# A change to a kernel

A Trainium2 kernel in raw Bass. Each change is traced through the code before it is run; then its result is given, and at the end why.

## The inputs

From the reference program:

~~~python
D_MODEL = 1024
BATCH = 1
SEQ = 1024
DEPTH = 1
GRID_W = 64
CTX_LEN = 256
MLSTM_HEADS = 4
MLSTM_DH = 128
MLSTM_W = MLSTM_HEADS * MLSTM_DH
MLSTM_CHUNK = 64
QK_CONV = 3
N_GATES = 4 * MLSTM_HEADS
ATTN_HEADS = 8
KV_HEADS = 2
ATTN_DH = 64
ATTN_W = ATTN_HEADS * ATTN_DH
KV_W = KV_HEADS * ATTN_DH
GQA_GROUP = ATTN_HEADS // KV_HEADS
WINDOW = 128
ATTN_BLOCK = 128
ROPE_BASE = 10000.0
ROPE_AXIS_PAIRS = ATTN_DH // 4
MIX_W = MLSTM_W + ATTN_W
IN_SPLITS = (2 * MLSTM_W, 3 * MLSTM_W, 4 * MLSTM_W, 4 * MLSTM_W + N_GATES,
             4 * MLSTM_W + N_GATES + ATTN_W, 4 * MLSTM_W + N_GATES + ATTN_W + KV_W)
IN_COLS = 4 * MLSTM_W + N_GATES + ATTN_W + 2 * KV_W
D_FF = 2816
FFN_CONV = 3
EPS = 1e-6
POOL_WINDOWS = (2, 4, 8, 16)
POOL_GROUP = D_MODEL // 8
POOL_WIDTH = len(POOL_WINDOWS) * POOL_GROUP
DIL_PAIRS = ((128, 1), (512, 4), (2048, 16))
DIL_HEADS_PER_GROUP = 4
DIL_HEADS = len(DIL_PAIRS) * DIL_HEADS_PER_GROUP
DIL_HEAD_DIM = 64
REL_BUCKETS = 32
def setup_inputs(seed=0):
    out = dict(first_inputs(seed))
    for name, value in second_inputs(seed + 1).items():
        if name != "x":
            out[name + "_2"] = value
    return out
def setup_inputs(seed=0):
    import zlib
    import numpy as np
    out = dict(_drawn_inputs(seed))
    spreads = {}
    factors = {'ctx': 2.746,
     'norm_mix': 8.0,
     'norm_ffn': 7.132,
     'qk_conv_b': 64.0,
     'mlstm_norm': 8.0,
     'attn_sink': 8.0,
     'ffn_conv_b': 8.0,
     'attn_norm_g_2': 4.157,
     'pool_scale_2': 6.547,
     's5_a_re_2': 64.0,
     's5_a_im_2': 28.352,
     's5_log_dt_2': 30.144,
     's5_b_re_2': 40.448,
     's5_b_im_2': 39.688,
     's5_c_re_2': 40.776,
     's5_c_im_2': 39.776,
     'ffn_norm_g_2': 13.094,
     'final_norm_g_2': 8.019,
     'rel_bias_2': 3.092}
    for name, (base, spread) in spreads.items():
        noise = np.random.default_rng([zlib.crc32(name.encode()), seed]).standard_normal(out[name].shape)
        drawn = base * np.exp(spread * noise) if base else spread * noise
        out[name] = jnp.asarray(drawn.astype(out[name].dtype))
    for name, factor in factors.items():
        out[name] = (out[name] * factor).astype(out[name].dtype)
    return out
~~~

## The kernel

This version passes the check below. Parts that the changes do not touch are left out, as marked.

~~~python
from contextlib import ExitStack
import numpy as np
import concourse.bass as bass
from concourse import mybir
F32 = mybir.dt.float32
F32R = mybir.dt.float32r
ALU = mybir.AluOpType
ACT = mybir.ActivationFunctionType
AX = mybir.AxisListType
P = 128
D = 1024
DK = D // P
T = 1024
TC = 256
TA = T + TC
NB = T // P
# ... lines 17 to 35 left out
        self.sem, self.base = sem, 0
class Chain:
    def __init__(self, sem):
        self.sem, self.eng, self.base, self.n = sem, None, 0, 0
# ... lines 40 to 61 left out
        self.ps = ctx.enter_context(nc.psum_tensor("ps", [P, 8, BANK], F32))
# ... lines 63 to 70 left out
    def sem(self, name):
        sem = self.nc.alloc_semaphore(name=name)
        if not self.lasting:
            self.stage_sems.append(sem)
        return sem
# ... lines 76 to 79 left out
    def sb(self, name, shape, ctx=None, dtype=F32):
        self.names[name] = self.names.get(name, 0) + 1
        if self.names[name] > 1:
            name = f"{name}_{self.names[name]}"
        return (ctx or self.ctx).enter_context(self.nc.sbuf_tensor(name, shape, dtype))
# ... lines 85 to 189 left out
def build(nc, io):
    with ExitStack() as ctx:
# ... lines 192 to 196 left out
        ident, ones = c.sb("ident", [P, P]), c.sb("ones", [P, P])
# ... lines 198 to 204 left out
        x_saved = nc.dram_tensor("x_saved0", (P, DK, T), F32, kind="Internal").ap()
        mix_saved = nc.dram_tensor("mix_saved", (P, DK, T), F32, kind="Internal").ap()
        with ExitStack() as s1:
# ... lines 208 to 218 left out
            with ExitStack() as s2:
                mixT = mlstm(c, io, gates, ahead, late, xT, ident, mix_saved, ada, x_saved, s2)
# ... lines 221 to 241 left out
def opening(c, io, xT, ident, ones, ada, gains, gainx, h, h_hi, h_lo, x_saved, s5):
# ... lines 243 to 246 left out
    with ExitStack() as tmp:
# ... lines 248 to 265 left out
        vec_loaded, vec_turned, vec_ready, sc_ready, cleared, picked, dt_ready = (
            c.sem("op_" + n) for n in ("vec_loaded", "vec_turned", "vec", "sc", "cleared", "picked", "dt"))
        row_loaded, saved, wa_loaded = ([c.sem(f"op_{n}{s}") for s in range(count)] for n, count in (("rows", 4), ("saved", 2), ("wa", 5)))
        rooted, inverted, raw_turned, raw_dve, raw_act, n_turned, n_dve, n_act, squared = (
            c.sem("op_" + n) for n in ("root", "inverse", "raw", "raw_dve", "raw_act", "n", "n_dve", "n_act", "squared"))
# ... lines 271 to 285 left out
        with nc.Block() as block:
# ... lines 287 to 327 left out
            def _(pe):
# ... lines 329 to 354 left out
                def turn(g):
                    pe.wait_ge(row_copied, g + 1)
                    if g == 0:
                        pe.wait_ge(picked, 1)
                        pe.wait_ge(vec_ready, 1)
                    if g == EARLY:
                        pe.wait_ge(ada_early, 1)
                    for m in range(WC // P):
                        last = nc.tensor.matmul(acc[:, (WC // P) * g + m, :], ada_rows[:, g % 2, m * P:(m + 1) * P], pick[:, :], start=True, stop=True)
                    last.then_inc(turned, 1)
                def mod(g):
                    if g:
                        turn(g - 1)
                    else:
                        pe.wait_ge(sc_ready, 1)
# ... lines 370 to 389 left out
            def _(dve):
# ... lines 391 to 394 left out
                def constants():
# ... lines 396 to 398 left out
                    nc.vector.tensor_copy(vec_rows[32:48, 2, :].rearrange("q (g s) -> q g s", g=2),
                                          dt_rows[32:48, :].unsqueeze(2).to_broadcast([16, 2, 64])).then_inc(dt_ready, 1)
# ... lines 401 to 404 left out
                def inverse(b):
                    dve.wait_ge(rooted, b + 1)
                    step(nc.vector.reciprocal(rs[:, b:b + 1], ss[:, b:b + 1]))
                    if b >= 2:
                        dve.wait_ge(n_turned, b - 1)
                    nc.vector.tensor_scalar(diag[:, b % 2, :], ident[:, :], rs[:, b:b + 1], None, ALU.mult).then_inc(inverted, 1)
# ... lines 411 to 431 left out
                for b in range(LAST):
# ... lines 433 to 439 left out
                    if b < NBA:
                        inverse(b)
# ... lines 442 to 452 left out
            def _(act):
# ... lines 454 to 463 left out
                def conditioned():
                    act.wait_ge(vec_ready, 1)
                    act.wait_ge(cleared, 1)
                    nc.scalar.activation(sc[:, :, 0:2], c.vec[:, 0, 48:64].rearrange("p (j k) -> p k j", j=2), ACT.Silu).then_inc(sc_ready, 1)
# ... lines 468 to 510 left out
                for b in range(NBA, LAST):
                    for i in range(2):
                        mod_row(2 * b + i)
                        for k in range(4 * (b - NBA) + 2 * i, 4 * (b - NBA) + 2 * i + 2):
                            if k >= 2:
                                modulate(k, 0, T, 0)
                            modulate(k, T, TC, 1)
# ... lines 518 to 543 left out
class TileStream:
    def __init__(self, c, name, jobs, hi, lo, bank, bufs, per=3):
        self.per, self.products = per, 3 * DK // per
        self.c, self.jobs, self.hi, self.lo, self.bank = c, jobs, hi, lo, bank
# ... lines 548 to 554 left out
        for i, (loads, chunks, put, turn) in enumerate(jobs):
# ... lines 556 to 624 left out
    def pe(self, pe):
        nc, ps = self.c.nc, self.c.ps
        for slot in range(self.slots):
# ... lines 628 to 641 left out
            if j == self.per - 1 and q - 1 in self.turn_no:
                self.turn(pe, q - 1)
            yield
    def turn(self, pe, q):
        i, ci, at, size = self.chunks[q]
        bank, ident, stage, place = self.jobs[i][3]
        pe.wait_ge(self.emptied[q % 2], q // 2 + 1)
        if self.turn_no[q]:
            pe.wait_ge(self.taken, self.turn_no[q])
        for b in range(size // P):
            last = self.c.nc.tensor.transpose(self.c.ps[:, bank, b * P:(b + 1) * P], stage[:, at + b * P:at + (b + 1) * P], ident[:, :])
        last.then_inc(self.turned, 1)
# ... lines 654 to 686 left out
def attention(c, io, h_hi, h_lo, scratch, ident, mix_saved, bufs, gates):
    nc = c.nc
    w_in = io["w_in"][0].rearrange("(k p) n -> p k n", p=P)
    with ExitStack() as tmp:
        flat = scratch[:, :, :].rearrange("p k t -> p (k t)")
        qT = flat[:, 0:4 * T].rearrange("p (g t) -> p g t", g=4)
        kT = flat[:, 4 * T:4 * T + 2 * TA].rearrange("p (g t) -> p g t", g=KVH)
        va = flat[:, 4 * T + 2 * TA:4 * T + 3 * TA].rearrange("p (b e) -> p b e", e=P)
        mixT = c.sb("mixT", [P, DK, T], tmp)
        W = 3 * P
        stage = c.sb("stage", [P, TA], tmp)
        rope, swap = c.sb("rope", [P, 2, T], tmp), c.sb("swap", [P, P], tmp)
        mask, sink = c.sb("band", [P, W], tmp), c.sb("sink", [P, AH], tmp)
# ... lines 700 to 713 stand in the diff
            def put(eng, ci, at, size, acc):
                if m:
                    eng.wait_ge(roped, m)
                if m == 1:
                    eng.wait_ge(st_.turned, 3)
                if m == 0 and ci == 2:
                    c.act.on(nc.scalar)(nc.scalar.mul(kT[0:64, 0, T:TA], acc[0:64], 0.125))
                    return nc.scalar.mul(kT[64:128, 1, T:TA], acc[64:128], 0.125)
                dst = stage[:, at:at + size]
                return eng.tensor_copy(dst, acc) if eng is nc.vector else eng.copy(dst, acc)
# ... lines 724 to 728 left out
        def values_take(eng, b, n, acc):
            return eng.tensor_copy(va[:, b:b + n, :], acc) if eng is nc.vector else eng.copy(va[:, b:b + n, :], acc)
        def gate_put(m):
            def put(eng, ci, at, size, acc):
                dst = mixT[:, m, at:at + size]
# ... lines 734 to 757 left out
        def side_pe(pe):
            def rotate(m):
# ... lines 760 to 764 left out
                if units_before(m):
                    pe.wait_ge(band_read, units_before(m))
# ... lines 767 to 769 left out
            def scores(u):
# ... lines 771 to 775 left out
                if u:
                    pe.wait_ge(band_read, u)
                    pe.wait_ge(ctx_read, u)
                if u >= 2:
                    pe.wait_ge(t_c0, u - 1)
                if u >= 3:
                    pe.wait_ge(y_out, u - 2)
# ... lines 783 to 786 left out
                for h, r in enumerate(part):
                    last = nc.tensor.matmul(c.ps[:, C + h, 0:TC], q[h], kT[r, g // 2, T:TA], start=True, stop=True)
                last.then_inc(sc_ready, 1)
            def tile_at(x):
                return (TR + x // 4, (x % 4) * P) if x < 8 else (C, TC + (x - 8) * P)
            def turn(u):
                lo, hi, off = band(units[u][0])
                nk = (hi - lo) // P + 2
                pe.wait_ge(exp_ready, u + 1)
                if u:
                    pe.wait_ge(t_dve, u)
                    pe.wait_ge(t_act, u)
                if u == 0:
                    st_.wait_job(pe, 1)
                    pe.wait_ge(st_.taken, 3)
                if u + 1 < N:
                    pe.wait_ge(ctx_read, u + 2)
                for x in range(2 * nk):
                    bank, at = tile_at(x)
                    last = nc.tensor.transpose(c.ps[:, bank, at:at + P], lg[:, u % 2, x // nk, (x % nk) * P:(x % nk + 1) * P], ident[:, :])
                last.then_inc(t_ready, 1)
            def outputs(u):
                n, g = units[u]
                lo, hi, off = band(n)
                nk = (hi - lo) // P + 2
                pe.wait_ge(t_dve, u + 1)
                pe.wait_ge(t_act, u + 1)
                if u + 2 < N:
# ... lines 815 to 831 stand in the diff
                elif kind == "s" and u < N:
# ... lines 833 to 843 stand in the diff
            def rotate(m):
                dve.wait_ge(swapped, m + 1)
                sw = c.ps[:, A:A + 2, :].rearrange("p b t -> p (b t)")
                for lo, hi, dst, s in ([(0, P, qT[:, m - 1, :], 1.0)] if m else
                                       [(0, 64, kT[0:64, 0, 0:T], 0.125), (64, P, kT[64:128, 1, 0:T], 0.125)]):
                    step(nc.vector.scalar_tensor_tensor(dst, sw[lo:hi, :], s, rope[lo:hi, 1, :], ALU.mult, ALU.mult))
                    step(nc.vector.scalar_tensor_tensor(stage[lo:hi, 0:T], stage[lo:hi, 0:T], s, rope[lo:hi, 0, :], ALU.mult, ALU.mult))
                    step(nc.vector.tensor_tensor(dst, dst, stage[lo:hi, 0:T], ALU.add))
                dve.nop().then_inc(roped, 1)
            def top(u):
# ... lines 854 to 858 left out
                dve.wait_ge(sc_ready, u + 1)
                if u >= 2:
                    dve.wait_ge(t_ready, u - 1)
                step(nc.vector.tensor_tensor(lg[:, s, :, 0:bw], c.ps[:, A:A + 2, 0:bw],
                                             mask[:, off:off + bw].unsqueeze(1).to_broadcast([P, 2, bw]), ALU.add))
                dve.nop().then_inc(band_read, 1)
                step(nc.vector.tensor_copy(lg[:, s, :, bw + TC], sink[:, 2 * g:2 * g + 2]))
                dve.wait_ge(ctx_read, u + 1)
                step(nc.vector.tensor_reduce(st[:, u % 4, 0, :], lg[:, s, :, 0:bw + TC + 1], AX.X, ALU.max))
                step(nc.vector.tensor_scalar(st[:, u % 4, 0, :], st[:, u % 4, 0, :], -1.0, None, ALU.mult))
                dve.nop().then_inc(max_ready, 1)
            def turned(u):
                dve.wait_ge(t_ready, u + 1)
# ... lines 872 to 886 stand in the diff
                elif kind == "s" and u < N:
                    top(u)
# ... lines 889 to 894 stand in the diff
            step = c.act.on(act)
            def context(u):
                lo, hi, off = band(units[u][0])
                bw, s = hi - lo, u % 2
                act.wait_ge(sc_ready, u + 1)
                if u >= 2:
                    act.wait_ge(t_ready, u - 1)
                nc.scalar.copy(lg[:, s, :, bw:bw + TC], c.ps[:, C:C + 2, 0:TC]).then_inc(ctx_read, 1)
            def exps(u):
                lo, hi, off = band(units[u][0])
# ... lines 905 to 911 stand in the diff
                last.then_inc(exp_ready, 1)
            def turned(u):
                nk = (band(units[u][0])[1] - band(units[u][0])[0]) // P + 2
                act.wait_ge(t_ready, u + 1)
                if u >= 2:
                    act.wait_ge(pv_ready, u - 1)
                to = pt[:, u % 2].rearrange("p h x q -> p (h x q)")
                if nk == 5:
                    nc.scalar.copy(to[:, 2 * BANK:2 * BANK + 2 * P], c.ps[:, C, TC:TC + 2 * P]).then_inc(t_c0, 1)
# ... lines 921 to 930 stand in the diff
                nc.scalar.activation(mixT[:, 2 * x:2 * x + 2, :], mixT[:, 2 * x:2 * x + 2, :], ACT.Sigmoid).then_inc(gated, 1)
            for kind, u in plan:
                if kind == "s":
                    if u < N:
                        context(u)
                    if u == 0:
                        exps(0)
                elif kind == "o":
                    if u + 2 < N:
# ... lines 940 to 946 stand in the diff
                        gate(GATED[u])
                yield
            gate(1)
        def side_sp(sp):
            for kind, u in plan:
                if kind == "rope" and u == 0:
                    sp.dma_start(swap[:, :], io["k_swap"]).then_inc(consts, 16)
                    sp.dma_start(rope[:, :, :], io["k_rope"]).then_inc(consts, 16)
                    sp.dma_start(mask[:, :], io["k_band"]).then_inc(consts, 16)
                    sp.dma_start(sink[:, :], bass.AP(io["attn_sink"].tensor, 0, [[0, P], [1, AH]])).then_inc(consts, 16)
                if kind == "rope" and u == 1:
# ... lines 958 to 961 left out
                if kind == "t" and u and u % NB == 0:
                    g = u // NB - 1
                    sp.wait_ge(y_out, NB * (g + 1))
                    sp.dma_start(mix_saved[:, 4 + g, :], mixT[:, 4 + g, :]).then_inc(mix_stored, 16)
                yield
            for x in range(2):
                sp.wait_ge(gated, x + 1)
                for m in (2 * x, 2 * x + 1):
                    sp.dma_start(mix_saved[:, m, :], mixT[:, m, :]).then_inc(mix_stored, 16)
        first = [0, 1] + order[1:order.index(1)] + order[order.index(1) + 1:]
        with nc.Block() as block:
            @block.sync
            def _(sp):
# ... lines 975 to 978 left out
                sp.wait_ge(mix_stored, 16 * 8)
# ... lines 980 to 998 left out
def mlstm(c, io, st, ahead, late, xT, ident, mix_saved, ada, x_saved, s2):
    nc = c.nc
    R = 32 + MH
# ... lines 1002 to 1012 left out
    with ExitStack() as tmp:
        PADW = TA + 3
        pad = c.sb("pad", [P, PADW], tmp)
        li, lf, C = (c.sb("gate_" + n, [R, TA], tmp) for n in ("i", "f", "c"))
        gb = c.sb("gb", [R, 2], tmp)
        zero = c.sb("zero", [R, P], tmp)
        small = c.sb("small", [R, 4, NBA], tmp)
        fall = c.sb("fall", [R, NBA], tmp)
# ... lines 1021 to 1024 left out
        def gate_put(eng, ci, at, size, acc):
            eng.wait_ge(cleared, 2)
            chain = c.dve.on(eng) if eng is nc.vector else c.act.on(eng)
            for x, (d, dst) in enumerate(((0, li), (0, lf), (1, li), (1, lf))):
                if ci == 2:
                    to = slice(0, TC)
                elif d:
                    to = slice(TA - at - size, TA - at)
                else:
                    to = slice(TC + at, TC + at + size)
# ... lines 1035 to 1063 left out
        st.jobs[0][2] = gate_put
# ... lines 1065 to 1095 left out
        spans = [(slice(T, TA), slice(0, TC)), (slice(0, T), slice(TC, TA))]
        natural = ((slice(T, TA), slice(0, TC)), (slice(0, T), slice(TC, TA)))
        def gates_dve(dve):
# ... lines 1099 to 1108 left out
            step(nc.vector.scalar_tensor_tensor(lf[:, :], lf[:, :], 0.0, C[:, :], ALU.min, ALU.subtract))
# ... lines 1110 to 1118 left out
            for b in range(NBA):
                cut = slice(b * P, (b + 1) * P)
                step(nc.vector.tensor_tensor_scan(C[:, cut], zero[:, :], li[:, cut], NEG, ALU.add, ALU.max))
# ... lines 1122 to 1125 left out
            step(nc.vector.tensor_tensor(small[:, 1, :], blk(C)[:, :, P - 1], small[:, 0, :], ALU.add))
# ... lines 1127 to 1131 left out
            before = small[:, 2, 1:NBA - 1].unsqueeze(2).to_broadcast([R, NB, P])
            step(nc.vector.tensor_tensor(blk(C)[:, 2:NBA, :], blk(C)[:, 2:NBA, :], before, ALU.max))
            yield
            step(nc.vector.tensor_tensor(lf[:, TC:TA], lf[:, TC:TA], C[:, TC:TA], ALU.add))
            yield
            for d in range(2):
                step(nc.vector.tensor_scalar(flat[64 + 32 * d:64 + 32 * d + MH, at + TA + 1:at + TA + 1 + T], rev(lf[rows_of(d), TC:TA], d), -1.0, 88.0, ALU.mult, ALU.min))
                yield
            step(nc.vector.tensor_tensor(blk(lf)[:, 2:NBA, :], before, blk(C)[:, 2:NBA, :], ALU.subtract))
            yield
            for d in range(2):
                step(nc.vector.tensor_copy(carry[rows_of(d), :], rev(lf[rows_of(d), TC:TA], d)))
                yield
                step(nc.vector.tensor_scalar(negC[rows_of(d), :], rev(C[rows_of(d), TC:TA], d), -1.0, None, ALU.mult))
# ... lines 1146 to 1153 left out
            step(nc.vector.tensor_tensor(blk(li), blk(li), small[:, 1, :].unsqueeze(2).to_broadcast([R, NBA, P]), ALU.add))
            yield
            for d in range(2):
                for nat_s, proc_s in natural:
                    step(nc.vector.tensor_copy(C[rows_of(d), nat_s], rev(li[rows_of(d), proc_s], d)))
# ... lines 1159 to 1170 left out
        def gates_act(act):
            step = c.act.on(act)
            act.wait_ge(soft_wanted, 1)
            step(nc.scalar.activation(C[:, :], lf[:, :], ACT.Abs))
            step(nc.scalar.activation(C[:, :], C[:, :], ACT.Exp, scale=-1.0))
            step(nc.scalar.activation(C[:, :], C[:, :], ACT.Ln, bias=1.0))
# ... lines 1177 to 1192 left out
        def gates_pe(pe):
# ... lines 1194 to 1203 left out
            for b in range(NBA):
                for w, src in enumerate((lf, C)):
# ... lines 1206 to 1245 left out
    mixT = mlstm_chunks(c, late, qkT, v, negC, carry, keyw, floor, decay, sel, c.vec[:, 0, 116:120], ident, mix_saved)
# ... lines 1247 to 1254 left out
    def __init__(self, load, split, bank, early, vector=None):
        self.load, self.split, self.bank, self.early, self.vector = load, split, bank, early, vector
# ... lines 1257 to 1278 left out
def product_norm(c, name, w, k_tiles, src, x, gate, first, bufs, h, gain, shift=None, outer=None, save=None, other=None, ahead=None, in_place=False, kept=None, lead=None, follow=None):
    nc = c.nc
    K, R, DEFER = k_tiles, 5, 4
# ... lines 1282 to 1356 left out
    def scalar(act):
        step = c.act.on(act)
# ... lines 1359 to 1364 left out
        def inverse(half):
            mean = c.ps[:, late[-1] if half == 0 else mean_bank, :]
            act.wait_ge(mean_ready, half + 1)
            if half == 0:
                act.wait_ge(added, 1)
            else:
                act.wait_ge(squared, 2 * DK)
            nc.scalar.activation(r1(half), mean, ACT.Ln, scale=1.0 / D, bias=c.eps[:, 0:1]).then_inc(mean_read, 1)
            act.wait_ge(mean_read, (half + 1) if outer is None else 3 * half + 1)
            if outer is not None:
                step(nc.scalar.activation(root(half), r1(half), ACT.Exp, scale=-1.0))
                act.nop().then_inc(mean_read, 1)
            nc.scalar.activation(r1(half), r1(half), ACT.Exp, scale=-0.5).then_inc(r_ready, 1)
            if outer is not None:
                act.wait_ge(mean_read, 3 * half + 3)
                step(nc.scalar.activation(r12(half), root(half), ACT.Ln, scale=1.0 / D, bias=c.eps[:, 0:1]))
                act.wait_ge(r_ready, 2 * half + 1)
                nc.scalar.activation(r12(half), r12(half), ACT.Exp, scale=-0.5).then_inc(r_ready, 1)
# ... lines 1383 to 1408 left out
    def vector(dve):
        step = c.dve.on(dve)
# ... lines 1411 to 1438 left out
        def inverse(half):
            if outer is None:
                dve.wait_ge(r_ready, half + 1)
                return
            dve.wait_ge(mean_ready, half + 1)
            dve.wait_ge(mean_read, 3 * half + 2)
            nc.vector.tensor_tensor(root(half), c.ps[:, late[0] if half == 0 else mean_bank + 1, :], root(half), ALU.mult).then_inc(mean_read, 1)
            dve.wait_ge(r_ready, 2 * half + 2)
            step(nc.vector.tensor_tensor(r12(half), r12(half), r1(half), ALU.mult))
# ... lines 1448 to 1498 left out
        step = c.pool.on(pool)
# ... lines 1500 to 1577 left out
def seven_down(c, name, w, x, gate, first, h, gain, outer, save, ahead, kept, lead):
    nc = c.nc
    KH, R, S, H, DONE = FK // 2, 5, 4, DK // 2, 2
    N = 7 * KH
# ... lines 1582 to 1587 left out
    lo = put("lo", [P, R, 2, BANK], F32R, H_AT + 4 * S * BANK + 8 * R * BANK)
# ... lines 1589 to 1601 left out
    bank = lambda q, j: c.ps[:, (ODD if q % 2 else EVEN)[j], :]
# ... lines 1603 to 1654 left out
    def scalar(act):
        step = c.act.on(act)
# ... lines 1657 to 1660 left out
        def inverse(half):
            mean = bank(half, 0)
            act.wait_ge(mean_ready, half + 1)
            nc.scalar.activation(r1(half), mean, ACT.Ln, scale=1.0 / D, bias=c.eps[:, 0:1]).then_inc(mean_read, 1)
            act.wait_ge(mean_read, (half + 1) if outer is None else 3 * half + 1)
            if outer is not None:
                step(nc.scalar.activation(root(half), r1(half), ACT.Exp, scale=-1.0))
                act.nop().then_inc(mean_read, 1)
            nc.scalar.activation(r1(half), r1(half), ACT.Exp, scale=-0.5).then_inc(r_ready, 1)
            if outer is not None:
                act.wait_ge(mean_read, 3 * half + 3)
                step(nc.scalar.activation(r12(half), root(half), ACT.Ln, scale=1.0 / D, bias=c.eps[:, 0:1]))
                act.wait_ge(r_ready, 2 * half + 1)
                nc.scalar.activation(r12(half), r12(half), ACT.Exp, scale=-0.5).then_inc(r_ready, 1)
# ... lines 1675 to 1710 left out
    def vector(dve):
        step = c.dve.on(dve)
# ... lines 1713 to 1735 left out
        def inverse(half):
            if outer is None:
                dve.wait_ge(r_ready, half + 1)
                return
            dve.wait_ge(mean_ready, half + 1)
            dve.wait_ge(mean_read, 3 * half + 2)
            nc.vector.tensor_tensor(root(half), bank(half, 1), root(half), ALU.mult).then_inc(mean_read, 1)
            dve.wait_ge(r_ready, 2 * half + 2)
            step(nc.vector.tensor_tensor(r12(half), r12(half), r1(half), ALU.mult))
# ... lines 1745 to 1844 left out
        step = c.pool.on(pool)
# ... lines 1846 to 1908 left out
def seven_products(c, io, name, w, h, plain, shift, spots, kept, taps, follow):
    nc = c.nc
    ring_at, free_at = spots
    RING, N, H = 8, 7, DK // 2
# ... lines 1913 to 1932 left out
    READ = {1: 1, 2: 4, 3: 6, 4: 2, 5: 5, 6: 7}
    order = [(0, 0), (0, 1), (1, 0), (1, 1)] + [(t, i) for t in range(FK) for i in range(2 if t < 2 else 0, N)]
    place = {step: e for e, step in enumerate(order)}
    stored, sums_stored = ([c.sem(f"{name}_{n}{s}") for s in range(2)] for n in ("stored", "sums_stored"))
# ... lines 1937 to 1958 left out
    def store(sp, t):
        sp.wait_ge(out_made, t + 1)
        if t % 2:
            sp.dma_start(kept[:, t // 2, 1:3, :], out[:, 1, :].rearrange("p (s n) -> p s n", s=2)).then_inc(stored[1], 16)
        else:
            sp.dma_start(kept[:, t // 2, 0, :], out[:, 0, LEFT]).then_inc(stored[0], 16)
# ... lines 1965 to 1968 left out
    def sums_of_pair(dve, pair):
# ... lines 1970 to 1980 left out
        dve.wait_ge(stored[0], 16 * (pair + 1))
# ... lines 1982 to 2011 left out
    def lead_load(sp, u):
# ... lines 2013 to 2020 left out
        elif u == 14:
            for sem in stored + sums_stored:
# ... lines 2023 to 2040 left out
    def multiply(dve, t):
        dve.wait_ge(act_made, t + 1)
        if t >= 2:
            dve.wait_ge((stored if t % 2 else sums_stored)[1], 16 * (t // 2))
# ... lines 2045 to 2211 left out
def mlstm_chunks(c, late, qkT, v, negC, carry, keyw, floor, decay, sel, mgain, ident, saved):
# ... lines 2213 to 2216 left out
    units = [(d, j, (NB + j, NB + 1 - j)[d] if j < 2 else (j - 2, NBA - 1 - j)[d]) for j in range(NBA) for d in range(2)]
    N = len(units)
# ... lines 2219 to 2224 left out
    with ExitStack() as tmp:
        ktok, hsum, mask, sq = carve(late[:, 0], [NBA * 512, NB * 512, 2 * P, 512])
        mixT = carve(late[:, 1], [DK * T])[0].rearrange("p (k t) -> p k t", k=DK)
# ... lines 2228 to 2234 left out
        st = c.sb("ml_st", [P, 2, 2, MH, E1], tmp)
# ... lines 2236 to 2240 left out
        (a_ready, e_ready, s_ready, w_ready, bc_ready, qs_ready, vw_ready, c_ready, st_ready, o_ready, o_taken, h_ready,
         part_ready, part_used, sq_ready, rs_ready, hn_ready, t_ready, y_ready) = (
            c.sem("ml_" + n) for n in ("arg", "exp", "score", "w", "bc", "qs", "vw", "cst", "st", "out", "out_taken", "h",
# ... lines 2244 to 2247 left out
        O, C = wide(4), wide(6)
        with nc.Block() as block:
            @block.sync
            def _(sp):
                sp.dma_start(mixT, saved).then_inc(mix_loaded, 16)
# ... lines 2253 to 2268 left out
        with nc.Block() as block:
            @block.tensor
            def _(pe):
                def prepare(u):
# ... lines 2273 to 2278 left out
                    nc.tensor.matmul(heads(0), ident[:, :], mask[:, d, :].unsqueeze(1).to_broadcast([P, MH, P]), start=True, stop=False,
                                     skip_group_check=True)
# ... lines 2281 to 2317 left out
                def turn(n):
                    b = closing[n]
                    pe.wait_ge(hn_ready, n + 1)
                    if n:
                        pe.wait_ge(y_ready, n)
                    for h in range(MH):
                        last = nc.tensor.transpose(heads(3)[:, h, :], hsum[:, b, h, :], ident[:, :])
                    last.then_inc(t_ready, 1)
# ... lines 2326 to 2390 left out
            def _(dve):
# ... lines 2392 to 2404 left out
                def state(u):
# ... lines 2406 to 2410 left out
                    if j == 0:
                        nc.vector.tensor_copy(new, C).then_inc(st_ready, 1)
# ... lines 2413 to 2439 left out
                def scale(n):
                    b = closing[n]
                    dve.wait_ge(rs_ready, n + 1)
                    nc.vector.tensor_tensor(hsum[:, b], hsum[:, b], ss[:, b, :].unsqueeze(2).to_broadcast([P, MH, P]), ALU.mult).then_inc(hn_ready, 1)
                def store(n):
# ... lines 2445 to 2447 left out
                    dve.wait_ge(t_ready, n + 1)
# ... lines 2449 to 2507 left out
def turn_out(c, io, xT, ident, down):
    nc = c.nc
    SLOTS, EARLY = 4, NB // 2
    rows = nc.alloc_sbuf_tensor_at("out_rows", [P, SLOTS, D], F32, offset=H_AT)
    turned, dve_copied, act_copied = c.sem("out_turned"), c.sem("out_dve"), c.sem("out_act")
    stored = [c.sem(f"out_stored{s}") for s in range(SLOTS)]
    bank = lambda b, half: c.ps[:, 4 + 2 * (b % 2) + half, :]
    def free(eng, b):
        if b >= SLOTS:
            eng.wait_ge(stored[b % SLOTS], 16 * (b // SLOTS))
# ... lines 2518 to 2539 left out
    def sync(sp):
        for b in range(NB):
# ... lines 2542 to 2546 left out
            sp.dma_start(io["out"][0, b * P:(b + 1) * P, :], rows[:, b % SLOTS, :]).then_inc(stored[b % SLOTS], 16)
        for s in range(SLOTS):
            sp.wait_ge(stored[s], 16 * (NB // SLOTS))
    return Programs(sync, scalar, vector, lambda pool: None, tensor)
class Stream:
    def __init__(self, c, name, jobs, hi, lo, turn_bank, ctx, at=None):
        self.c, self.jobs, self.hi, self.lo, self.turn_bank = c, jobs, hi, lo, turn_bank
# ... lines 2554 to 2561 left out
        self.units = 2 * len(jobs)
# ... lines 2563 to 2606 left out
    def pe(self, pe):
        nc, ps = self.c.nc, self.c.ps
        def turn(i, x):
            if not 0 <= i < len(self.jobs) or self.jobs[i][2] is None:
                return
            number = 2 * self.turn_no[i] + x
            for h in range(2):
                pe.wait_ge(self.emptied[h], i + 1)
            if number:
                pe.wait_ge(self.taken, number)
            for b in range(4):
                last = nc.tensor.transpose(ps[:, self.turn_bank, b * P:(b + 1) * P], self.jobs[i][2](self.stage, 4 * x + b), self.ident)
            last.then_inc(self.turned, 1)
# ... lines 2620 to 2704 left out
def pool_and_dilated(c, io, st, ahead, yT, spare, ident, s2):
# ... lines 2706 to 2785 left out
    st.stage = c.sb("stage", [P, T], s2)
# ... lines 2787 to 2789 left out
    sub_ready, e_ready, y_ready, y_turned, y_copied = (c.sem("dily_" + n) for n in ("sub", "exp", "y", "turned", "copied"))
# ... lines 2791 to 2797 left out
    def side_pe(pe):
# ... lines 2799 to 2819 left out
        for n in range(3):
            sem, cut, qk, (lg, pt) = dsem[n], cuts[n], qk_of[n], (lgpt_of[n][:, 0], lgpt_of[n][:, 1])
            vd = v_dil[:, n % 2]
            def scores(b):
# ... lines 2824 to 2831 left out
                last.then_inc(sem["scores"], 1)
            def turn(b):
                pe.wait_ge(sem["exp"], b + 1)
                if b:
                    pe.wait_ge(sem["t_dve"], b)
                    pe.wait_ge(sem["t_act"], b)
                for part in range(1 + cut[b][1]):
                    for m in range(DH):
                        last = nc.tensor.transpose(c.ps[:, TR + part, m * P:(m + 1) * P], lg[:, b % 2, part, m * P:(m + 1) * P], ident[:, :])
                last.then_inc(sem["t"], 1)
            def outputs(b):
                prev = cut[b][1]
                pe.wait_ge(sem["t_dve"], b + 1)
                pe.wait_ge(sem["t_act"], b + 1)
# ... lines 2846 to 2852 left out
                last.then_inc(sem["pv"], 1)
# ... lines 2854 to 2871 left out
        for s in range(N_MIX):
            b = s - 2
            if 0 <= b < NB:
# ... lines 2875 to 2877 left out
                if b == NB - 1:
                    last.then_inc(y_turned, 1)
            yield
    def side_dve(dve):
        step = c.dve.on(dve)
# ... lines 2883 to 2908 left out
        for n in range(3):
            sem, cut, (lg, pt) = dsem[n], cuts[n], (lgpt_of[n][:, 0], lgpt_of[n][:, 1])
            bs = bias[:, n % 2]
            def largest(b):
                s, parts = b % 2, 1 + cut[b][1]
                dve.wait_ge(sem["scores"], b + 1)
# ... lines 2915 to 2927 left out
            def turned(b):
                dve.wait_ge(sem["t"], b + 1)
                if b >= 2:
                    dve.wait_ge(sem["pv"], b - 1)
                step(nc.vector.tensor_copy(pt[:, b % 2, 0, :], c.ps[:, TR, :]))
                dve.nop().then_inc(sem["t_dve"], 1)
                step(nc.vector.reciprocal(stat[:, b, 2, :], stat[:, b, 1, :]))
            def output(b):
                dve.wait_ge(sem["pv"], b + 1)
                if b == 0 and n:
                    dve.wait_ge(o_stored, (64, 80)[n - 1])
                step(nc.vector.tensor_tensor(o[:, b, 0:DH * DE].rearrange("p (h r e) -> p r h e", r=2, e=DE),
                                             c.ps[:, OB, 0:DH * DE].rearrange("p (h r e) -> p r h e", r=2, e=DE),
                                             stat[:, b, 2, :].rearrange("p (r h) -> p r h", r=2).unsqueeze(3).to_broadcast([P, 2, 2, DE]), ALU.mult))
                dve.nop().then_inc(sem["o"], 1)
# ... lines 2943 to 2988 left out
    def side_act(act):
        step = c.act.on(act)
# ... lines 2991 to 2996 left out
        for s in range(N_POOL):
            for n, h in pieces[2 * s:2 * s + 2]:
                act.dma_start(skewed[ORDER[n], h:h + 1], off[h:h + 1, ORDER[n], :].unsqueeze(1).to_broadcast([1, P, SKEW])).then_inc(skew_stored[n], 16)
# ... lines 3000 to 3005 left out
        for n in range(3):
            sem, cut, (lg, pt) = dsem[n], cuts[n], (lgpt_of[n][:, 0], lgpt_of[n][:, 1])
            def exps(b):
# ... lines 3009 to 3013 left out
                act.nop().then_inc(sem["exp"], 1)
            def turned(b):
                act.wait_ge(sem["t"], b + 1)
                if b >= 2:
                    act.wait_ge(sem["pv"], b - 1)
                if cut[b][1]:
                    step(nc.scalar.copy(pt[:, b % 2, 1, :], c.ps[:, TR + 1, :]))
                act.nop().then_inc(sem["t_act"], 1)
# ... lines 3022 to 3041 left out
        act.wait_ge(y_turned, 1)
# ... lines 3043 to 3045 left out
    def side_sp(sp):
# ... lines 3047 to 3055 left out
        for sem in ahead[2]:
# ... lines 3057 to 3070 left out
        for n in range(3):
            for s in range(N_DIL):
                if n == 2 and s == N_DIL - 1:
                    sp.wait_ge(dsem[2]["pv"], NB)
# ... lines 3075 to 3107 left out
def stick_branch(c, io, w_in, xn_hi, xn_lo, yT, spare, ident, ones, u_dram, s2):
# ... lines 3109 to 3132 left out
    st = Stream(c, "py", jobs, xn_hi, xn_lo, None, s2)
# ... lines 3134 to 3139 left out
    units = []
# ... lines 3141 to 3145 left out
    N = len(units)
    ended, e = [], 0
    for h, half, kb, q0, n, total in units:
        e += n == total - 1
        ended.append(e)
    z_ready, l_ready, sp_ready, hi_ready, lo_ready, sum_ready, arg_ready, r_ready, w_ready, pv_ready, y_ready, made, d_ready = (
        c.sem("sb_" + n + "_done") for n in ("z", "l", "sp", "hi", "lo", "sum", "arg", "r", "w", "pv", "y", "made", "d"))
# ... lines 3153 to 3155 left out
    if True:
        def side_pe(pe):
            def logits(u):
                h, half, kb, q0, n, _ = units[u]
# ... lines 3160 to 3166 left out
                if own(u):
                    last = nc.tensor.matmul(c.ps[:, 2 + u % 2, q0:q0 + P], ident[:, :], tri[:, 1, :], start=False, stop=True,
                                            skip_group_check=True)
                last.then_inc(z_ready, 1)
            def sums(u):
                q0, n = units[u][3], units[u][4]
                R = c.ps[:, 4 + u % 2, :]
# ... lines 3174 to 3180 left out
                nc.tensor.matmul(R[:, q0:BANK], later[:, :], s_lo[:, u % 4, q0:BANK], start=False, stop=True,
                                 skip_group_check=True).then_inc(sum_ready, 1)
            def rest_of_block(u):
                q0, n, total = units[u][3:6]
                R = c.ps[:, 4 + u % 2, :]
# ... lines 3186 to 3191 left out
                nc.tensor.matmul(R[:, q0:BANK], upto[:, :], s_lo[:, u % 4, q0:BANK], start=False, stop=True,
                                 skip_group_check=True).then_inc(r_ready, 1)
            def values(u):
                h, half, kb, q0, n, total = units[u]
# ... lines 3196 to 3198 left out
                nc.tensor.matmul(c.ps[:, 6 + u % 2, q0:BANK], v[:, kb, h * SB_E:(h + 1) * SB_E], d[:, u % 4, q0:BANK],
                                 start=(n == 0), stop=(n == total - 1), skip_group_check=True).then_inc(pv_ready, 1)
# ... lines 3201 to 3214 left out
        def side_act(act):
# ... lines 3216 to 3226 left out
            def weights(u):
# ... lines 3228 to 3230 left out
            def emit(u):
                h, half, kb, q0, n, total = units[u]
                if n == total - 1:
                    act.wait_ge(pv_ready, u + 1)
# ... lines 3235 to 3262 left out
        def side_dve(dve):
# ... lines 3264 to 3268 left out
            def soft(u):
# ... lines 3270 to 3273 left out
                if u >= 4:
                    dve.wait_ge(pv_ready, u - 3)
# ... lines 3276 to 3327 left out
class S5Tables:
    def __init__(self, c, io, ident, s5, wide, ctx):
        self.c, self.io, self.ident, self.s5 = c, io, ident, s5
# ... lines 3331 to 3348 left out
        self.loaded, self.ramp_loaded, self.stored = (c.sem("s5_" + n) for n in ("loaded", "ramp_loaded", "stored"))
# ... lines 3350 to 3364 left out
    def act(self, act):
        nc, step = self.c.nc, self.c.act.on(act)
# ... lines 3367 to 3378 left out
        step(nc.scalar.activation(lbr, ab, ACT.Sin, scale=-1.0, bias=self.half_pi[:, 0:1]))
# ... lines 3380 to 3387 left out
        act.dma_start(self.s5["cp"], self.cp[:, :, :, :, :]).then_inc(self.stored, 16)
# ... lines 3389 to 3398 left out
        act.dma_start(self.s5["bm"], self.bm).then_inc(self.stored, 16)
# ... lines 3400 to 3404 left out
        act.dma_start(self.s5["cs"], cs).then_inc(self.stored, 16)
        yield
        act.wait_ge(self.k_taken, 9)
        act.dma_start(self.s5["kern"], self.kern).then_inc(self.stored, 16)
        act.wait_ge(self.stored, 64)
        yield
    def pool(self, pool):
        nc, step = self.c.nc, self.c.pool.on(pool)
# ... lines 3413 to 3427 left out
        c, nc, step = self.c, self.c.nc, self.c.dve.on(dve)
# ... lines 3429 to 3588 left out
def merge(c, io, s5, xn_hi, xn_lo, yT, spare, s2):
# ... lines 3590 to 3614 left out
    gated, y_summed, y_taken, added, waited = (c.sem("mg_" + n) for n in ("gated", "y_sum", "y_taken", "added", "waited"))
# ... lines 3616 to 3618 left out
    in_loaded, out_loaded, y_stored = ([c.sem(f"s5_{n}{m}") for m in range(4)] for n in ("in", "mats", "stored"))
# ... lines 3620 to 3634 left out
    def scalar(act):
        for j, (i, k, g, first, _) in enumerate(steps):
# ... lines 3637 to 3647 left out
            if not g and first:
# ... lines 3649 to 3651 left out
                for m in range(M):
                    nc.scalar.activation(sig[:, m, :], c.ps[:, m, :], ACT.Sigmoid).then_inc(gated, 1)
# ... lines 3654 to 3664 left out
    def vector(dve):
        def take(i):
            for m in range(M):
                dve.wait_ge(y_summed, i * M + m + 1)
                dve.wait_ge(gated, i * M + m + 1)
# ... lines 3670 to 3723 left out
        step = c.pool.on(pool)
# ... lines 3725 to 3798 left out
    def tensor(pe):
# ... lines 3800 to 3820 left out
        def gate_rows():
            pe.wait_ge(y_back, 16 * 4)
            for t in range(4):
                pe.wait_ge(glu_loaded[t % 2], 32 * (t // 2 + 1))
                if t == 0:
                    pe.wait_ge(gated, GLU_AT * M)
# ... lines 3827 to 3836 left out
        for j, (i, k, g, first, last_k) in enumerate(steps):
# ... lines 3838 to 3847 left out
            if first and g:
                if i:
                    pe.wait_ge(gated, i * M)
# ... lines 3851 to 3885 left out
    def lead_bank(pe, m):
        if m < M:
            pe.wait_ge(gated, len(segs) * M)
# ... lines 3889 to 3976 left out
~~~

## The check

Each version is built for the chip and then run in the instruction-level simulator with its race detector on. The run must end, and the outputs must be finite and agree with the reference within bounds. A version can fail by a data race, a semaphore race, a deadlock, NaN or inf, wrong values, a read of memory that it has not written, or a refusal by the build. The simulator fills memory that was never written with NaN and refuses most reads of bytes that still belong to an earlier tile.

## Change 1, to the kernel above

~~~diff
--- before.py
+++ after.py
@@ -700,14 +700,14 @@
         lg = c.sb("lg", [P, 2, 2, W + TC + 1], tmp)
         st = c.sb("st", [P, 4, 3, 2], tmp)
         pt = c.sb("pt", [P, 2, 2, 5, P], tmp)
-        y = c.sb("y", [P, 2, P], tmp)
+        rb = c.sb("rb", [P, 2, P], tmp)
         A, C, TR = 2, 4, 6
         units = [(n, g) for g in range(AH // 2) for n in range(NB)]
         N = len(units)
         consts, dup, swapped, roped = (c.sem("at_" + n) for n in ("consts", "dup", "swapped", "roped"))
-        sc_ready, band_read, ctx_read, max_ready, exp_ready, t_ready, t_dve, t_c0, t_act, pv_ready, y_scaled, y_turned, y_out, gated, mix_stored = (
-            c.sem("at_" + n) for n in ("scores", "band_read", "ctx_read", "max", "exp", "t", "t_dve", "t_c0", "t_act", "pv", "y_scaled",
-                                       "y_turned", "y_out", "gated", "stored"))
+        sc_ready, band_read, ctx_read, max_ready, exp_ready, t_ready, t_dve, t_c0, t_act, pv_ready, rb_ready, rb_back, y_out, gated, mix_stored = (
+            c.sem("at_" + n) for n in ("scores", "band_read", "ctx_read", "max", "exp", "t", "t_dve", "t_c0", "t_act", "pv", "rb", "rb_back",
+                                       "y_out", "gated", "stored"))
         def cols(at):
             return [(0, w_in[:, :, at:at + P])]
         def to_stage(m):
@@ -815,17 +815,15 @@
                     pe.wait_ge(ctx_read, u + 3)
                 if u:
                     pe.wait_ge(y_out, u)
-                for h in range(2):
-                    for x in range(nk):
-                        kb = lo // P + x if x < nk - 2 else NB + x - (nk - 2)
-                        last = nc.tensor.matmul(c.ps[:, C + 1, TC + 64 * h:TC + 64 * h + 64],
-                                                pt[:, u % 2].rearrange("p h x q -> p (h x) q")[:, h * nk + x, :],
-                                                va[:, kb, (g // 2) * 64:(g // 2) * 64 + 64],
-                                                start=(x == 0), stop=(x == nk - 1), skip_group_check=True)
+                pe.wait_ge(rb_ready, u + 1)
+                nc.tensor.transpose(c.ps[:, C + 1, TC + P:TC + 2 * P], rb[:, u % 2, :], ident[:, :])
+                weights = pt[:, u % 2].rearrange("p h x q -> p (h x) q")
+                for x in range(nk):
+                    kb = lo // P + x if x < nk - 2 else NB + x - (nk - 2)
+                    for h in range(2):
+                        last = nc.tensor.matmul(c.ps[64 * h:64 * h + 64, C + 1, TC:TC + P], va[:, kb, (g // 2) * 64:(g // 2) * 64 + 64],
+                                                weights[:, h * nk + x, :], start=(x == 0), stop=(x == nk - 1), skip_group_check=True)
                 last.then_inc(pv_ready, 1)
-            def turn_output(u):
-                pe.wait_ge(y_scaled, u + 1)
-                nc.tensor.transpose(c.ps[:, C + 1, TC + P:TC + 2 * P], y[:, u % 2, :], ident[:, :]).then_inc(y_turned, 1)
             for kind, u in plan:
                 if kind == "rope":
                     rotate(u)
@@ -833,11 +831,8 @@
                     scores(u)
                 elif kind == "o" and u >= 0:
                     outputs(u)
-                elif kind == "t":
-                    if u:
-                        turn_output(u - 1)
-                    if u < N:
-                        turn(u)
+                elif kind == "t" and u < N:
+                    turn(u)
                 yield
         def side_dve(dve):
             step = c.dve.on(dve)
@@ -872,15 +867,17 @@
                 if u >= 2:
                     dve.wait_ge(pv_ready, u - 1)
                 nc.vector.tensor_copy(pt[:, u % 2].rearrange("p h x q -> p (h x q)")[:, 0:BANK], c.ps[:, TR, :]).then_inc(t_dve, 1)
+            def inverse(u):
+                dve.wait_ge(exp_ready, u + 1)
+                if u >= 2:
+                    dve.wait_ge(y_out, u - 1)
+                nc.vector.reciprocal(rb[:, u % 2, :].rearrange("p (h e) -> p h e", h=2),
+                                     st[:, u % 4, 1, :].unsqueeze(2).to_broadcast([P, 2, 64])).then_inc(rb_ready, 1)
             def scale(u):
-                dve.wait_ge(exp_ready, u + 1)
-                step(nc.vector.reciprocal(st[:, u % 4, 2, :], st[:, u % 4, 1, :]))
+                n, g = units[u]
                 dve.wait_ge(pv_ready, u + 1)
-                if u >= 2:
-                    dve.wait_ge(y_turned, u - 1)
-                nc.vector.tensor_tensor(y[:, u % 2, :].rearrange("p (h e) -> p h e", h=2),
-                                        c.ps[:, C + 1, TC:TC + P].rearrange("p (h e) -> p h e", h=2),
-                                        st[:, u % 4, 2, :].unsqueeze(2).to_broadcast([P, 2, 64]), ALU.mult).then_inc(y_scaled, 1)
+                dve.wait_ge(rb_back, u + 1)
+                nc.vector.tensor_tensor(mixT[:, 4 + g, n * P:(n + 1) * P], c.ps[:, C + 1, TC:TC + P], rb[:, u % 2, :], ALU.mult).then_inc(y_out, 1)
             for kind, u in plan:
                 if kind == "rope":
                     rotate(u)
@@ -889,6 +886,7 @@
                 elif kind == "o" and u >= 0:
                     scale(u)
                 elif kind == "t" and u < N:
+                    inverse(u)
                     turned(u)
                 yield
         def side_act(act):
@@ -905,7 +903,7 @@
                 bw, s = hi - lo, u % 2
                 act.wait_ge(max_ready, u + 1)
                 if u >= 4:
-                    act.wait_ge(y_scaled, u - 3)
+                    act.wait_ge(rb_ready, u - 3)
                 for h in range(2):
                     last = nc.scalar.activation(lg[:, s, h, 0:bw + TC + 1], lg[:, s, h, 0:bw + TC + 1], ACT.Exp,
                                                 bias=st[:, u % 4, 0, h:h + 1], accum_out=st[:, u % 4, 1, h:h + 1])
@@ -921,10 +919,9 @@
                 else:
                     act.nop().then_inc(t_c0, 1)
                 nc.scalar.copy(to[:, BANK:2 * BANK], c.ps[:, TR + 1, :]).then_inc(t_act, 1)
-            def output(u):
-                n, g = units[u]
-                act.wait_ge(y_turned, u + 1)
-                nc.scalar.copy(mixT[:, 4 + g, n * P:(n + 1) * P], c.ps[:, C + 1, TC + P:TC + 2 * P]).then_inc(y_out, 1)
+            def bring(u):
+                act.wait_ge(pv_ready, u + 1)
+                nc.scalar.copy(rb[:, u % 2, :], c.ps[:, C + 1, TC + P:TC + 2 * P]).then_inc(rb_back, 1)
             def gate(x):
                 for m in (2 * x, 2 * x + 1):
                     st_.wait_job(act, 6 + m)
@@ -940,7 +937,7 @@
                         exps(u + 2)
                 elif kind == "t":
                     if u:
-                        output(u - 1)
+                        bring(u - 1)
                     if u < N:
                         turned(u)
                     if u in GATED:
~~~

### Trace

1. Hunks in order.
- Hunk 1: `y` [P,2,P] becomes `rb` [P,2,P], the same bytes. Semaphores `y_scaled`, `y_turned` become `rb_ready`, `rb_back`.
- Hunk 2: PE `outputs(u)` waits `rb_ready`, transposes `rb[:, u % 2]` to bank 5 (C+1) columns 384:512, then multiplies with operands exchanged into bank 5 columns 256:384, head h on partitions 64h to 64h+63. `turn_output` goes.
- Hunk 3: the PE "t" entry only turns.
- Hunk 4: DVE gains `inverse(u)`; `scale(u)` writes `mixT` and increments `y_out`.
- Hunk 5: `inverse(u)` runs before `turned(u)` at "t".
- Hunk 6: `exps` waits `rb_ready` u-3.
- Hunks 7 and 8: ACT `output` becomes `bring(u)`, copying bank 5 columns 384:512 back to `rb[:, u % 2]` and incrementing `rb_back`.

2. Values. `inverse` puts 1/sum[q,h] into `rb[q, 64h+e]`. Its transpose is [(h e), q], constant over e. The product is `va[k, e].T @ weights[k, q]`, hence [e, q] on partitions 64h+e. The old path scaled [q, (h e)] and transposed it to [(h e), q]. Both give the same rows and columns of `mixT[:, 4 + g, n * P:(n + 1) * P]`. The index `h * nk + x` and `kb` are unchanged: with nk = 5 they run 0..4 and 5..9. No value fault here.

3. Are the operands legal? The stationary operand is [128,64], the moving operand [128,128], and the output is 64 partitions starting at 0 or 64 with 128 fp32 columns ending at 384, inside one bank. The Trainium skill's TensorE page has the column tile follow the output's start partition at 0/32/64/96. `scale` has one PSUM input and one SBUF input, both starting at partition 0, so the single-PSUM-input rule holds. `bring` is ACT from PSUM to SBUF. `inverse` reads a broadcast SBUF view and writes 128 values. Nothing illegal appears.

4. Do the interleaved accumulation groups spoil each other? The order is x=0 h=0 (start), x=0 h=1 (start), x=1 h=0, and so on. The Trainium skill's PSUM page limits a `first_mm` clear to the bank times the quadrants written: h=0 covers quadrants 0 and 1, h=1 covers 2 and 3. Neither clears the other's bits. The clears come after the rb transpose, but they clear bits and leave data, and nothing accumulates onto columns 384:512. The two heads differ only in column tile, which the same page allows in one bank. The sums are intact.

5. Bank 5 in time. The waits fit a plan of s(0), then s(i+1), o(i-1), t(i); the lines that build it are left out. `outputs(u)` waits `ctx_read` u+3, so `context(u+2)` has finished reading banks 4 and 5. It waits `y_out` u, so `scale(u-1)` has read bank 5. ACT and DVE both read bank 5 for unit u: `bring(u)` waits `pv_ready` u+1, and `scale(u)` waits `rb_back` u+1, which only `bring(u)` raises. They are serial. `scores(u+2)` writes banks 4 and 5 after `y_out` u, covering unit u-1, and precedes `outputs(u)` in PE order. At u=5, `scores(7)` waits `y_out` 5, meaning unit 4 is done. At the end `outputs(30)` skips the context wait, but `outputs(29)` had waited `ctx_read` 32, the last one. No collision.

6. Slots of `rb`. Unit 0: DVE writes slot 0, `rb_ready` 1; PE transposes; `pv_ready` 1 sits on the last matmul, and the skill's TensorE page has matmuls complete in program order, so the transpose's read is over. ACT overwrites slot 0, `rb_back` 1; DVE reads it, `y_out` 1. Unit 2: `inverse(2)` waits `y_out` 1, raised by `scale(0)`, so every access of slot 0 is finished. Unit 31: slot 1 waits `y_out` 30, from unit 29. The DVE-to-DVE reuse has a real completion wait rather than queue order. Closed by `dve.wait_ge(y_out, u - 1)`.

7. Slots of `st`. `inverse(u)` waits `exp_ready` u+1 before reading sums. `exps(4)` waits `rb_ready` 1, raised when `inverse(0)` completes, so slot 0's sums are consumed. `top(u+4)` rewrites the negated maximum in field 0; DVE has seen `exp_ready` u+1 even earlier than before. Field 2 is no longer read or written. The old `y_scaled` gate also implied `pv_ready`; `exps` writes only `lg` and `st`, and `lg` reuse is held by `t_ready` u-1 in `context` and `top`.

8. `mixT` and removed waits. `mixT[:, 4 + g]` is written only by `scale`; the SP store waits `y_out` NB*(g+1): 8, 16, 24, 32. The 32 increments all come from DVE. `gate` touches entries 0..3. Every old waiter on `y_scaled` or `y_turned` has gone or been renamed. `turn(u)` writes bank 4 columns 256:512 and banks 6 and 7, guarded by `ctx_read`, `t_dve` and `t_act`, none of which rested on `turn_output`.

9. Is there a wait cycle within the side programs? DVE at o(u) needs `bring(u)`, which stands at ACT t(u+1). Before it ACT runs `turned(u)`, `context(u+2)` and `exps(u+2)`. Those need PE `turn(u)`, `scores(u+2)` and DVE `top(u+2)`, all ahead of o(u) on their engines; `exps(u+2)` also needs `rb_ready` u-1, from `inverse(u-2)`. PE `outputs(u)` needs `inverse(u)` at DVE t(u) and `scale(u-1)` at o(u-1). For u=0 every one is met; for u=15, `bring(15)` needs `pv_ready` 16, PE needs `rb_ready` 16 and `y_out` 15, both earlier on DVE. For u=31, `bring(31)` is at t(32), which the SP's store for g=3 also needs. No cycle.

10. Does the projection stream close one? DVE at o(u) now depends on ACT reaching the next plan entry, so ACT's stream work in between counts. Previously `pv_ready` u+1 already made DVE wait for `context(u+2)`, hence for any `gate` at t(u). The added reach is about one entry. The stream's take and split lines and the driver are left out, and so are the rope positions. The printed waits, such as `emptied[q % 2]` with two banks, suggest slack, but it cannot be counted fully. This remains a risk and not a found fault.

11. Forecast. Values, bank ownership, slot reuse and side-program order all close. The riskiest new access is ACT overwriting `rb` between the PE read and the DVE read, closed by `act.wait_ge(pv_ready, u + 1)` and `dve.wait_ge(rb_back, u + 1)`. A hang through the unseen stream interleaving is the residual doubt. The version is expected to pass.

Verdict before the run: it passes the check (chance of passing: 80 in 100).

### Result

The version passed the check. It also gave the right result on a Trainium2 chip.

## Why change 1 passed

A near version failed with a data race:

~~~text
PsumBankConflict: PSUM bank conflict (core 0): Activation READ(ps) and the earlier PE WRITE(ps) both use PSUM bank 5, partitions 0-31, and nothing orders them: the earlier instruction is PE instruction #745 and engine Activation is only synchronized with PE instructions through #738.
Prior Instruction I-1977 :  PE Matmult out=[dt.float32@ps_set+2816:[[4096, 64], [1, 128]]] in=[dt.float32@pt_set+384:[[2560, 128], [1, 128]], dt.float32@xT_set+7808:[[8192, 128], [1, 64]]] start_tensor_calc=False stop_tensor_calc=True tile_size=(128, 64) tile_position=(0, 0) 
[cut]
~~~

From that version to this one:

~~~diff
--- before.py
+++ after.py
@@ -706,6 +706,6 @@
         N = len(units)
         consts, dup, swapped, roped = (c.sem("at_" + n) for n in ("consts", "dup", "swapped", "roped"))
-        sc_ready, band_read, ctx_read, max_ready, exp_ready, t_ready, t_dve, t_c0, t_act, pv_ready, rb_ready, rb_turned, rb_back, y_out, gated, mix_stored = (
-            c.sem("at_" + n) for n in ("scores", "band_read", "ctx_read", "max", "exp", "t", "t_dve", "t_c0", "t_act", "pv", "rb", "rb_turned", "rb_back",
+        sc_ready, band_read, ctx_read, max_ready, exp_ready, t_ready, t_dve, t_c0, t_act, pv_ready, rb_ready, rb_back, y_out, gated, mix_stored = (
+            c.sem("at_" + n) for n in ("scores", "band_read", "ctx_read", "max", "exp", "t", "t_dve", "t_c0", "t_act", "pv", "rb", "rb_back",
                                        "y_out", "gated", "stored"))
         def cols(at):
@@ -817,5 +817,5 @@
                     pe.wait_ge(y_out, u)
                 pe.wait_ge(rb_ready, u + 1)
-                nc.tensor.transpose(c.ps[:, C + 1, TC + P:TC + 2 * P], rb[:, u % 2, :], ident[:, :]).then_inc(rb_turned, 1)
+                nc.tensor.transpose(c.ps[:, C + 1, TC + P:TC + 2 * P], rb[:, u % 2, :], ident[:, :])
                 weights = pt[:, u % 2].rearrange("p h x q -> p (h x) q")
                 for x in range(nk):
@@ -921,5 +921,5 @@
                 nc.scalar.copy(to[:, BANK:2 * BANK], c.ps[:, TR + 1, :]).then_inc(t_act, 1)
             def bring(u):
-                act.wait_ge(rb_turned, u + 1)
+                act.wait_ge(pv_ready, u + 1)
                 nc.scalar.copy(rb[:, u % 2, :], c.ps[:, C + 1, TC + P:TC + 2 * P]).then_inc(rb_back, 1)
             def gate(x):
~~~

The easiest place to break was PSUM bank 5 (`C + 1`). In `outputs(u)` the PE transposes `rb` into columns 384:512. It then writes 2*nk product matmuls into columns 256:384 of the same bank. `bring(u)` reads columns 384:512 on ACT. The columns are disjoint, but the PSUM page's rule goes by bank × quadrant, so ACT must wait for the products as well as the transpose.

`act.wait_ge(pv_ready, u + 1)` does this: `pv_ready` is raised by the last product, and the TensorE page has matmuls complete in program order. DVE is kept out by `dve.wait_ge(rb_back, u + 1)`. The next outputs wait for `y_out`.

In the near version `bring` waited on `rb_turned`, raised by the transpose. The message shows ACT ordered only through PE #738, while #745 writes offset 2816 = 5*512 + 256: bank 5, column 256, with 64 output partitions and tile_position (0, 0). That is a head-0 product with stop True. Its `pt` offset 384 = 3*128 is x = 3, so nk = 4. #738 is likely the transpose: the head-0 product at x = 3 is the seventh after it.

The trace in hindsight. The forecast was right. Steps 5 and 6 decided it, through `pv_ready` and `rb_back`. Step 5 argues the ACT and DVE readers, and step 6 uses `pv_ready` for the bytes of `rb`. Neither states that `bring` must also stay clear of the product writes in bank 5, which is what the near version broke.

Step 10 is false in "The added reach is about one entry". By step 9's own order, ACT goes from `context(u+2)` at s(u+2) through o(u) to t(u+1), two entries further. That order and the stream interleaving rest on left-out lines. The passing run settles step 10's hang doubt in the simulator, and the separate chip run gave the right result.

To carry over. When a PSUM result shares a bank and quadrant with matmuls issued after it, check that its reader on another engine waits for the last of those matmuls, or that any it does not wait for themselves wait for the reader, since the conflict rule goes by bank and quadrant and not by column.
